# A change to a kernel

A Trainium2 kernel in raw Bass. Each change is traced through the code before it is run; then its result is given, and at the end why.

## The inputs

From the reference program:

~~~python
D_MODEL = 2048
BATCH = 1
SEQ = 512
DEPTH = 1
DEC_BATCH = 8
DEC_SEQ = 1
PAST_LEN = 4096
PAGE_SIZE = 128
GROUP_WIDTH = D_MODEL // 4
SSD_WIDTH = GROUP_WIDTH
SSD_HEAD_DIM = 64
SSD_HEADS = SSD_WIDTH // SSD_HEAD_DIM
SSD_GROUPS = 2
SSD_STATE = 64
SSD_CONV = 4
SSD_CHUNK = 128
XBC_WIDTH = SSD_WIDTH + 2 * SSD_GROUPS * SSD_STATE
S5_WIDTH = GROUP_WIDTH
S5_CH = 16
S5_GROUPS = S5_WIDTH // S5_CH
S5_STATE = 64
SC_WIDTH = GROUP_WIDTH
SC_CONV = 3
POOL_WIDTH = GROUP_WIDTH
POOL_WINDOWS = (2, 4, 8, 16)
POOL_GROUP = POOL_WIDTH // len(POOL_WINDOWS)
POOL_HIST = max(POOL_WINDOWS) - 1
N_MEM = 256
XA_HEADS = 4
XA_HEAD_DIM = D_MODEL // XA_HEADS
D_FF = 4 * D_MODEL
EPS = 1e-6
IN_SPLIT_SIZES = (SSD_WIDTH, XBC_WIDTH, SSD_HEADS, S5_WIDTH, SC_WIDTH, SC_WIDTH, SC_WIDTH, POOL_WIDTH)
IN_WIDTH = sum(IN_SPLIT_SIZES)
kernel_name = 'hymba_ssd_s5_conv_pool_step'
~~~

The reference program's inputs, by name, type and shape:

~~~text
x_prompt: float32 [1, 512, 2048]
x_sample: float32 [8, 1, 2048]
mem_prompt: float32 [1, 256, 2048]
state_ssd_conv: float32 [1, 8, 3, 768]
state_ssd: float32 [1, 8, 8, 64, 64]
state_s5_re: float32 [1, 8, 32, 64]
state_s5_im: float32 [1, 8, 32, 64]
state_sconv: float32 [1, 8, 2, 512]
state_pool: float32 [1, 8, 15, 512]
cache_mem_k: float32 [1, 8, 256, 4, 512]
cache_mem_v: float32 [1, 8, 256, 4, 512]
norm_mix_g: float32 [1, 2048]
w_in: float32 [1, 2048, 3848]
ssd_conv_w: float32 [1, 4, 768]
ssd_conv_b: float32 [1, 768]
ssd_dt_bias: float32 [1, 8]
ssd_a_log: float32 [1, 8]
ssd_d: float32 [1, 8]
s5_lam_re: float32 [1, 32, 64]
s5_lam_im: float32 [1, 32, 64]
s5_log_dt: float32 [1, 32]
s5_b_re: float32 [1, 32, 64, 16]
s5_b_im: float32 [1, 32, 64, 16]
s5_c_re: float32 [1, 32, 16, 64]
s5_c_im: float32 [1, 32, 16, 64]
s5_d: float32 [1, 512]
s5_w_glu: float32 [1, 512, 512]
s5_b_glu: float32 [1, 512]
sc_conv_w: float32 [1, 3, 512]
pool_w: float32 [1, 4, 128, 128]
pool_scale: float32 [1, 512]
mix_out_g: float32 [1, 2048]
w_out: float32 [1, 2048, 2048]
norm_xa_g: float32 [1, 2048]
norm_mem_g: float32 [1, 2048]
w_q: float32 [1, 2048, 2048]
w_k: float32 [1, 2048, 2048]
w_v: float32 [1, 2048, 2048]
w_o: float32 [1, 2048, 2048]
norm_mlp_g: float32 [1, 2048]
w_up: float32 [1, 2048, 8192]
w_down: float32 [1, 8192, 2048]
final_norm_g: float32 [2048]
~~~

## The kernel

This version passes the check below. Parts that the changes do not touch are left out, as marked.

~~~python
from contextlib import ExitStack
import numpy as np
import concourse.bass as bass
from concourse import mybir
from concourse.alu_op_type import AluOpType as ALU
F32 = mybir.dt.float32
F32R = mybir.dt.float32r
ACT = mybir.ActivationFunctionType
AX = mybir.AxisListType
P = 128
D = 2048
KT = D // P
SEQ = 512
NS = 8
TOK = SEQ + NS
HALF = TOK // 2
LAST = SEQ - HALF - P
# ... lines 18 to 26 left out
NST = 16
# ... lines 28 to 34 left out
T_KV, T_OUT, T_Q, T_O, T_MLP = 15, 31, 39, 47, 55
# ... lines 36 to 43 left out
LC = 8
NCH = SEQ // LC
NY, NU = NCH + 1 + NS, NCH + 1 + 2 * NS
S5_A = [8 + 8 * f for f in range(4)]
S5_B = [11] + [n + 2 for n in S5_A[1:]]
S5_C = [n + 3 - (n == 11) for n in S5_B]
# ... lines 50 to 55 left out
def constants():
# ... lines 57 to 67 left out
    for g, w in enumerate(POOL_W):
# ... lines 69 to 78 left out
    def __call__(self, ins, sem=None):
        sem = sem or self.own
# ... lines 81 to 94 left out
def build(nc, io, consts_ap, outs):
# ... lines 96 to 107 left out
    R_B = R_A + 2 * KT * TOK * 4
# ... lines 109 to 122 left out
    with ctx:
        def sem(name):
            return ctx.enter_context(nc.semaphore(name))
# ... lines 126 to 145 left out
        xnat = at("xnat", [P, 5, D], R_B)
        mnat = at("mnat", [P, 2, D], R_B + 32768)
        msq = at("msq", [P, D], R_B + 24576)
        grow = at("grow", [6 * KT, P], R_B + 57344)
# ... lines 150 to 179 left out
        yc = at("yc", [P, 8, NY], R_H + 4096)
        fw = at("fw", [P, P], R_H + 6432)
        turn = at("turn", [P, 2, NST, NCH], R_H + 23808)
        BU = R_B + 32768
        uc = at("uc", [P, 32, NU], BU)
        hc = at("hc", [P, 2, 4, NY], BU + 10368)
        rot = at("rot", [P, 3, 4, NCH], BU + 12704)
# ... lines 187 to 191 left out
        rho = at("rho", [P, 4, NCH], BU + 22624)
# ... lines 193 to 259 left out
        s5o = small("s5o", [P, 2, NS + 1, NST])
# ... lines 261 to 272 left out
        pTd = at("pTd", [P, 2, 258], DEAD)
        qs = at("qs", [P, 4, 48], DEAD + 2080, F32R)
        qhl = at("qhl", [48, XAD], SQT, F32R)
        lin = ctx.enter_context(nc.psum_tensor("lin", [P, 4, 512], F32))
        aux = ctx.enter_context(nc.psum_tensor("aux", [P, 4, 512], F32))
        s = Signals()
        s.cst_in = sem("cst_in")
        s.gain_in = sem("gain_in")
        s.row_tr = sem("row_tr")
        s.pair_ev = sem("pair_ev")
# ... lines 283 to 288 stand in the diff
        s.mem_in = sem("mem_in")
        s.st_in = sem("st_in")
        s.s5_in = sem("s5_in")
        s.xs_st = sem("xs_st")
        s.raw0 = sem("raw0")
        s.raw1 = sem("raw1")
        s.rawx0 = sem("rawx0")
        s.rawx1 = sem("rawx1")
        s.w_hi = sem("w_hi")
        s.w_lo = sem("w_lo")
# ... lines 299 to 323 left out
        s.s5_dv = sem("s5_dv")
# ... lines 325 to 368 left out
        s.mx_pool = sem("mx_pool")
# ... lines 370 to 428 left out
        s.dve_own = sem("dve_own")
# ... lines 430 to 439 left out
        x_in = (s.x_in0, s.x_in1, s.x_in2, s.x_in3)
# ... lines 441 to 449 left out
        def lin_tile(b):
            return lin[:, 2 * b:2 * b + 2, 0:HALF]
# ... lines 452 to 459 left out
        def dv_n(f, e):
            return 1 + 3 * f + e
# ... lines 462 to 475 left out
            if t < 20:
                return (C_C, C_HV, C_B)[(t - 8) % 3] + P * ((t - 8) // 3)
            return C_POOL + P * (t - 20) if t < 24 else C_XBC + P * (t - 24)
        def stored(t):
            return 4 <= t < 8 or t >= 24
        def staged(t):
            n = t - 4 if t < 8 else t - 20
            return n, (sqt[:], ssq[:])[n] if n < 2 else stg[:, n % 2, :]
        ctx.enter_context(nc.allow_non_contiguous_dma(reason="small parameters and states"))
# ... lines 485 to 496 stand in the diff
                if pos >= 2:
                    sp.wait_ge(s.w_hi, pos - 1)
                    sp.wait_ge(s.w_lo, 2)
                slot = FIRST[pos]
                sp.dma_start(raw[:, pos % 2, :].rearrange("p (k n) -> p k n", n=P),
                             kp(io["w_in"])[:, 8 * (slot % 2):8 * (slot % 2) + 8,
                                            C_U5 + P * (slot // 2):C_U5 + P * (slot // 2) + P]).then_inc(raw_rdy[pos % 2], 16)
            def load(T, slot, src, shape):
                sp.wait_ge(s.w_hi, 4 * T + (slot - 1))
                sp.wait_ge(s.w_lo, 4 * T + (slot - 1))
                dst = raw[:, slot % 2, :].rearrange("p (k n) -> p k n", n=shape)
                sp.dma_start(dst, src).then_inc(raw_rdy[slot % 2], 16)
            def load_kv(g, src):
                n = 4 * T_KV + g
                if g < 2 or g >= 4 * KVX + 2:
                    sp.wait_ge(s.w_hi, n - 1)
                    sp.wait_ge(s.w_lo, n - 1)
                elif g >= 4:
                    sp.wait_ge(s.w_hi, n - 3)
                    sp.wait_ge(s.w_lo, n - 3)
                dst, ready, _ = kv_raw(g)
                sp.dma_start(dst.rearrange("p (k n) -> p k n", n=512), src).then_inc(ready, 16)
            def load_pair(T, w, col, k0=0, turned=0):
                load_slots(T, w, col, range(4), k0, turned)
            def load_slots(T, w, col, slots, k0=0, turned=0):
                for slot in slots:
                    load(T, slot, kp(w)[:, bass.ds(k0 + 8 * ((slot + turned) % 2), 8), bass.ds(col + P * (slot // 2), P)], P)
# ... lines 524 to 532 stand in the diff
            load_first(3)
            dma(ones[:], consts_ap[:, 128:256], s.cst2_in)
            dma(causal[:], consts_ap[:, 256:384], s.cst2_in)
            dma(mks[:], consts_ap[:, 384:496], s.cst2_in)
            dma(dwt[:], kp(io["w_in"])[:, :, C_DT:C_DT + NH], s.cst2_in)
            dma(dtb[:, 0:1], io["ssd_dt_bias"].rearrange("(h a) -> h a", a=1), s.cst2_in)
            dma(dtb[:, 1:2], io["ssd_a_log"].rearrange("(h a) -> h a", a=1), s.cst2_in)
            for T in range(1, 15):
                if T == 13:
                    sp.wait_ge(s.s5_y, 4)
                    for i in range(2):
                        sp.dma_start(mnat[:, i, :], io["mem"][P * i:P * i + P, :]).then_inc(s.mem_in, 16)
# ... lines 545 to 547 left out
            for m, w in enumerate(("w_v", "w_k")):
# ... lines 549 to 553 left out
            def load_piece(hd, i):
                n = 16 * hd + i
                kv, b = i // NS, i % NS
                if n >= 4:
                    j = n - 4
                    if (j % 16) < NS:
                        sp.wait_ge(s.ss_ev, NS * (j // 16) + j % 16 + 1)
                    else:
                        sp.wait_ge(s.spv, 2 * (j // 16) + (j % 16 - NS) // 4 + 1)
                else:
                    sp.wait_ge(s.split_lo, 32 + 16)
                src = io["cache_k" if kv == 0 else "cache_v"][b].rearrange("(m p) n -> p m n", p=P)
                sp.dma_start(piece[:, n % 4, :, :], src[:, :, XAD * hd:XAD * hd + XAD]).then_inc(pc_in[n % 4], 16)
# ... lines 567 to 598 left out
            with sp.Fori(2, 8) as p:
                load_pair(p + T_O, io["w_o"], 256 * p)
            with sp.Fori(0, N_CHUNK) as c:
                with sp.Fori(0, 8) as p:
                    load_pair(16 * c + p + T_MLP, io["w_up"], 2048 * c + 256 * p)
                with sp.Fori(0, 8) as p:
                    load_pair(16 * c + p + (T_MLP + 8), io["w_down"], 256 * p, 16 * c)
            for c in range(4):
                sp.wait_ge(s.f_nat, taken(5 * c + 5, True))
                sp.wait_ge(s.f_dve, taken(5 * c + 5, False))
                w = slice(512 * c, 512 * c + 512)
                dma(outs["y_prompt"].rearrange("(t p) n -> p t n", p=P)[:, :, w], ynat[:, 0:4, w], s.out_st)
                dma(outs["y_sample"][:, w], ynat[0:NS, 4, w], s.out_st)
            sp.wait_ge(s.out_st, 16 * N_OUT)
        @block.gpsimd
        def _(pool):
# ... lines 615 to 629 left out
            def input_weights(f):
                w = slice(4 * f, 4 * f + 4)
                if f == 0:
                    pool.wait_ge(s.s5_dv, 1)
# ... lines 634 to 644 left out
            for n in range(8, 52):
                lo_unit(2 + n // 4, n % 4)
                if n - 3 in S5_A[0:3]:
                    input_weights(S5_A.index(n - 3) + 1)
# ... lines 649 to 662 left out
        def _(act):
            step = Steps(act, s.act_own)
            def hi_units(first, last, T0=T_KV):
                for g in range(first, last):
                    slot, n = g % 4, 4 * T0 + g
                    src, ready, count = kv_raw(n - 4 * T_KV)
                    act.wait_ge(ready, count)
                    act.wait_ge(s.pe_unit, n - 3)
                    act.activation(whi[:, slot, :], src, ACT.Copy).then_inc(s.w_hi, 1)
            def hi_first(pos):
                act.wait_ge(raw_rdy[pos % 2], 16 * (pos // 2 + 1))
                act.activation(whi[:, FIRST[pos], :], raw[:, pos % 2, :], ACT.Copy).then_inc(s.w_hi, 1)
            def hi_turn(T):
                hi_slots(T, range(4))
            def hi_slots(T, slots):
                for slot in slots:
                    late = not isinstance(T, int) or T > T_KV
                    act.wait_ge(raw_rdy[slot % 2], 32 * T + 16 * (slot // 2 + 1) - (16 * KVX if late else 0))
                    act.wait_ge(s.pe_unit, 4 * T + (slot - 3))
                    act.activation(whi[:, slot, :], raw[:, slot % 2, :], ACT.Copy).then_inc(s.w_hi, 1)
# ... lines 683 to 692 stand in the diff
                rows(20 + 16 * i, 16, io[g].rearrange("(i h) n -> i (h n)", h=2))
            rows(52, 24, io["ssd_conv_w"].rearrange("j (k p) -> (j k) p", p=P))
            rows(76, 6, io["ssd_conv_b"].rearrange("(k p) -> k p", p=P))
            rows(82, 12, io["sc_conv_w"].rearrange("j (k p) -> (j k) p", p=P))
            for i, g in enumerate(("s5_d", "s5_b_glu", "pool_scale")):
                rows(94 + 4 * i, 4, io[g].rearrange("(k p) -> k p", p=P))
            def x_hi(k):
                act.wait_ge(s.x_ev, k + 1)
                act.activation(xh[:, k, :], xT[:, k, :], ACT.Copy, scale=gains[:, 0, k:k + 1]).then_inc(s.split_hi, 1)
            def x_squares(m):
                c, t = m // 4, m % 4
# ... lines 704 to 709 stand in the diff
                               accum_out=xss[0:n, t, c:c + 1]).then_inc(s.sq_done, 1)
                if t == 3:
                    for r in (slice(0, 4), slice(32, 32 + NS)):
                        act.activation(xsr[r, c, :], xnat[r, 4, w], ACT.Square, accum_out=xss[r, 4, c:c + 1]).then_inc(s.row_sq, 1)
            hi_first(0)
            act.wait_ge(s.row_tr, 1)
            step(act.activation(gains[:].rearrange("p a b -> p (a b)"), lin[:, 0, 0:96], ACT.Copy))
            def parameters():
                act.wait_ge(s.row_tr, 2)
                t = lin[:, 2, 0:106]
# ... lines 720 to 726 left out
            def root(n):
                act.wait_ge(s.inv_done, n + 1)
                t = rT[:, 0:5] if n <= 4 else rB[:]
                act.activation(t, t, ACT.Sqrt).then_inc(s.r_ready, 1)
            for k in range(KT):
# ... lines 732 to 744 left out
                if k == 13:
                    root(0)
# ... lines 747 to 772 left out
            for i, g in enumerate(("s5_b_re", "s5_b_im")):
                dma(bnat[:, i, :, :], io[g].rearrange("(i h) n k -> (h n) i k", h=2), s.s5_in)
            for i, g in enumerate(("s5_c_re", "s5_c_im")):
# ... lines 776 to 779 left out
            for i, g in enumerate(("state_s5_re", "state_s5_im")):
# ... lines 781 to 801 left out
            for i in range(LC):
                if i == 4:
                    hi_slots(3, (1,))
                dma(uc[16 * i:16 * i + 16, :, 0:NCH], lanes(su2)[:, :, NCH * (LC - 1 - i):NCH * (LC - i)], s.uc_in)
            dma(uc[112:128, :, NCH + 1:NY], lanes(su2)[:, :, SEQ:TOK], s.uc_in)
            dma(uc[0:16, :, NY:NU], lanes(su2)[:, :, SEQ:TOK], s.uc_in)
            def s5_weights(f):
                act.wait_ge(s.s5_mm, mm_n(f, 1))
                for c in range(2):
                    act.activation(etw[:, c, :, :].rearrange("p a b -> p (a b)"), aux[:, c, :], ACT.Copy).then_inc(s.s5_ac, 1)
                act.wait_ge(s.s5_mm, mm_n(f, 2))
                act.wait_ge(s.fp_st, 16 * (f + 1))
                act.activation(fw[:], aux[:, 2, 0:P], ACT.Copy).then_inc(s.s5_ac, 1)
                act.wait_ge(s.s5_ac, ac_n(f, 3))
                dma(fpad[f][:, 112:240], fw[:], s.fp_st)
# ... lines 817 to 822 left out
            def s5_rows_out(f):
                if f >= 1:
                    act.wait_ge(s.ys_st, 144 * f)
                for i in range(2):
                    act.wait_ge(s.s5_mm, mm_n(f, 4 + i))
                    act.activation(yc[:, i:8:2, :], aux[:, 2 + i, 0:4 * NY].rearrange("p (a b) -> p a b", a=4),
                                   ACT.Copy).then_inc(s.s5_ac, 1)
                act.wait_ge(s.s5_ac, ac_n(f, 5))
                for j in range(LC):
                    dma(lanes(ysd[f])[:, :, NCH * j:NCH * j + NCH], yc[16 * j:16 * j + 16, :, 0:NCH], s.ys_st)
                dma(lanes(ysd[f])[:, :, SEQ:TOK], yc[0:16, :, NCH + 1:NY], s.ys_st)
# ... lines 834 to 838 left out
            def s5_act(n):
                for at_, what in ((S5_A, s5_weights), ([m + 1 for m in S5_A], s5_toeplitz),
                                  (S5_C, s5_rows_out), ([m + 1 for m in S5_C], s5_rows_in)):
                    if n in at_:
                        what(at_.index(n))
# ... lines 844 to 876 left out
            for T in range(3, T_KV + 1):
                if T < T_KV:
                    hi_s5(T)
                else:
                    hi_units(0, 4)
# ... lines 882 to 895 left out
            hi_units(4, 6)
# ... lines 897 to 907 left out
            hi_units(6, 7)
# ... lines 909 to 911 left out
            for i in range(6):
                act.wait_ge(s.cv_acc, i + 1)
                act.activation(xc[:, i, :], xc[:, i, :], ACT.Silu).then_inc(s.cv_act, 1)
                for g in ((i - 1, i) if i in (1, 3) else ()):
                    act.wait_ge(s.glu_mm, g + 1)
                    act.activation(halves(sig[:, g, :]), aux[:, 2 * (g % 2):2 * (g % 2) + 2, 0:HALF],
                                   ACT.Sigmoid, bias=c4[:, 2, g:g + 1]).then_inc(s.glu_sig, 1)
                hi_units(7 + i, 8 + i)
            act.wait_ge(s.dt_done, 1)
            for j, rows in enumerate((sde[:, 0:8], dtw[:, 2, SEQ:TOK])):
                dma(dscr[64 * j:64 * j + 64].rearrange("(b h) -> h b", h=8), rows, s.ss_st)
            hi_units(13, 14)
            hi_units(14, 18)
# ... lines 925 to 930 left out
            for j in range(4):
# ... lines 932 to 940 left out
                if j >= 1:
                    hi_units(17 + j, 18 + j)
# ... lines 943 to 945 left out
            def norm_squares(j, ready, count):
                act.wait_ge(ready, count)
                for i in range(4):
                    act.wait_ge(s.ss_done, KT + 4 * j + max(i - 1, 0))
                    act.activation((sqt, hsq)[i % 2][:], y[:, 4 * NORM_ORDER[j] + i, :], ACT.Square).then_inc(s.sq_done, 1)
            norm_squares(0, s.glu_y, 1)
            hi_units(21, 22)
            for f in range(2):
                rows = slice(64 * f, 64 * f + 64)
                dma(hs[rows, :, :], io["state_ssd"].rearrange("b h (p n) -> (b h) p n", n=64)[:, 32 * f:32 * f + 32, :],
                    s.ss_s)
# ... lines 957 to 979 stand in the diff
            hi_units(47, 49)
            def sample_rows(step_):
                if step_ == 0:
                    act.wait_ge(s.ss_y, 1)
                    for f in range(2):
                        dma(yscr.rearrange("b h p -> (b h) p")[:, 32 * f:32 * f + 32], y64[64 * f:64 * f + 64, :], s.ss_yst)
                elif step_ == 1:
                    for f in range(2):
                        dma(outs["s_ssd"].rearrange("b h (p n) -> (b h) p n", n=64)[:, 32 * f:32 * f + 32, :],
# ... lines 989 to 992 left out
            for hd in range(NH):
# ... lines 994 to 1001 left out
                    act.activation(zt[:, i % 2, :], zt[:, i % 2, :], ACT.Silu).then_inc(s.z_act, 1)
                hi_units(49 + 2 * hd, 51 + 2 * hd - (hd == 7))
                if 1 <= hd <= 4:
                    sample_rows(hd - 1)
                if hd == 3:
                    kv_store(5)
            norm_squares(3, s.y_fin, 1)
            hi_units(64, 65)
            def mix_hi(k):
# ... lines 1011 to 1018 stand in the diff
            kv_store(7)
            for k in OUT_ORDER[8:12]:
                mix_hi(k)
            hi_units(67, 68)
            for i in range(2):
                act.wait_ge(kv_out[i], 16 * 4)
            for i in range(4):
                act.wait_ge(s.mixn, 12 + i + 1)
                mix_hi(i)
# ... lines 1028 to 1035 left out
            for j, n in enumerate(("re", "im")):
# ... lines 1037 to 1064 left out
            root(5)
# ... lines 1066 to 1072 left out
            for hd in range(XAH):
# ... lines 1074 to 1078 left out
                for tt in range(4):
                    n = 4 * hd + tt
                    if not last:
                        hi_units(W + tt, W + tt + 1, T_Q)
# ... lines 1083 to 1093 left out
                if not last:
                    hi_units(W + 4, W + 5, T_Q)
# ... lines 1096 to 1098 left out
                if not last:
                    hi_units(W + 5, W + 6, T_Q)
                    act.wait_ge(s.pv, 4 * hd + 4)
                    load_values(hd + 1)
                    hi_units(W + 6, W + 8, T_Q)
# ... lines 1104 to 1111 left out
            root(6)
# ... lines 1113 to 1144 left out
            for m, (c, t) in enumerate(turned_units):
# ... lines 1146 to 1151 left out
        def _(pe):
            step = Steps(pe, s.pe_own)
            def out_unit(T, i, half, t, hi, lo, ready, order):
# ... lines 1155 to 1159 left out
                if ready is None or i == 1:
                    ks.sort(key=lambda x: x[1])
                for n, f in ks:
                    k = order[n]
                    if ready is not None and i == 0 and f == 0:
                        pe.wait_ge(ready[0], ready[1] + (n + 1))
                    wh = whi[:, slot, P * (k % 8):P * (k % 8) + P]
                    wl = wlo[:, slot, P * (k % 8):P * (k % 8) + P]
                    for part, (w, m) in enumerate(((wh, hi), (wh, lo), (wl, hi))):
                        mm = pe.matmul(lin[:, 2 * i + f, 0:HALF], w, m[:, k, HALF * f:HALF * f + HALF],
                                       start=(n == 0 and part == 0), stop=(n == KT - 1 and part == 2))
                mm.then_inc(s.pe_unit, 1)
            def out_tile(T, i, t, hi, lo, ready, order=range(KT)):
                for half in range(2):
                    out_unit(T, i, half, t, hi, lo, ready, order)
            def pair(T, t, hi, lo, ready=None, order=range(KT)):
                out_tile(T, 0, t, hi, lo, ready, order)
                out_tile(T, 1, t + 1, hi, lo, ready, order)
# ... lines 1178 to 1189 left out
                mm.then_inc(s.stat_mm, 1)
            def statistics(n, count, bank):
                pe.wait_ge(s.ss_done, count)
                for f in range(2):
                    mm = pe.matmul(aux[:, bank + f, 0:HALF], ones[:], ssq[:, HALF * f:HALF * f + HALF],
                                   start=True, stop=True)
                mm.then_inc(s.stat_mm, 1)
            pe.wait_ge(s.cst_in, 16)
            for k in range(KT + 2):
                if k < KT:
# ... lines 1200 to 1205 stand in the diff
                    if k >= 2:
                        pe.wait_ge(s.split_lo, k - 1)
                    b, w = 2 * (k % 2), slice(P * k, P * k + P)
                    pe.transpose(aux[:, b, 0:P], xnat[:, 0, w], idn[:])
                    pe.transpose(aux[:, b, P:2 * P], xnat[:, 1, w], idn[:])
                    pe.transpose(aux[:, b, 2 * P:HALF], xnat[0:4, 4, w], idn[0:4, 0:4])
                    pe.transpose(aux[:, b + 1, 0:P], xnat[:, 2, w], idn[:])
                    pe.transpose(aux[:, b + 1, P:P + LAST], xnat[0:LAST, 3, w], idn[0:LAST, 0:LAST])
                    pe.transpose(aux[:, b + 1, P + LAST:HALF], xnat[32:32 + NS, 4, w], idn[32:32 + NS, 32:32 + NS]).then_inc(s.x_tr, 1)
                    if k == 0:
                        pe.wait_ge(s.gain_in, 16 * 8)
                        pe.transpose(lin[:, 0, 0:96], grow[:], idn[0:96, 0:96]).then_inc(s.row_tr, 1)
                if k == KT:
                    pe.wait_ge(s.r_ready, 1)
                    pe.wait_ge(s.split_lo, KT - 1)
                    for o, r, t in ((aux[:, 0, 0:P], slice(0, P), 0), (aux[:, 0, P:2 * P], slice(0, P), 1),
                                    (aux[:, 0, 2 * P:HALF], slice(0, 4), 4), (aux[:, 1, 0:P], slice(0, P), 2),
                                    (aux[:, 1, P:P + LAST], slice(0, LAST), 3),
                                    (aux[:, 1, P + LAST:HALF], slice(32, 32 + NS), 4)):
                        mm = pe.matmul(o, rT[r, t:t + 1].to_broadcast([r.stop - r.start, P]), idn[r, r], start=True, stop=True)
                    mm.then_inc(s.stat_mm, 1)
                def first_products(kk, i, parts):
# ... lines 1228 to 1230 left out
                    for part in parts:
                        w, m = ((wh, xh), (wh, xl), (wl, xh))[part]
                        for f in range(2):
                            mm = pe.matmul(lin[:, 2 * i + f, 0:HALF], w, m[:, kk, HALF * f:HALF * f + HALF],
# ... lines 1235 to 1258 left out
            for i in range(4):
                for f in range(2):
                    for j in range(4):
                        kk = 4 * i + j
                        mm = pe.matmul(aux[32 * j:32 * j + 32, 2 + f, 0:HALF], dw32[:, kk, :], xT[:, kk, HALF * f:HALF * f + HALF],
# ... lines 1264 to 1266 left out
            def s5_weights(f):
                pe.wait_ge(s.pool_own, 1 + 6 * (f + 1))
                pe.wait_ge(s.s5_dv, dv_n(f, 1))
                for c in range(2):
                    for i in range(4):
                        mm = pe.transpose(aux[:, c, P * i:P * i + P], eb[:, c, i, :, :].rearrange("p a b -> p (a b)"), idn[:])
                mm.then_inc(s.s5_mm, 1)
                if f >= 1:
                    pe.wait_ge(s.s5_ac, ac_n(f - 1, 5))
                for i in range(4):
                    for c in range(2):
                        mm = pe.matmul(aux[32 * i:32 * i + 32, 2, 0:P],
                                       bexp[:, c, 4 * f + i, :, :].rearrange("p a b -> p (a b)"),
                                       ca[:, c, i, 0:LC, :].rearrange("p a b -> p (a b)"), start=(c == 0), stop=(c == 1))
                mm.then_inc(s.s5_mm, 1)
            def s5_sums(f):
                pe.wait_ge(s.s5_ac, ac_n(f, 2))
                pe.wait_ge(s.uc_in, 160)
                for i in range(4):
                    for c in range(2):
                        for hh in range(2):
                            r = 64 * hh
                            mm = pe.matmul(aux[r:r + 64, c, NU * i:NU * i + NU], etw[:, c, i, r:r + 64],
# ... lines 1290 to 1296 stand in the diff
                    o = [aux[:, 2 + half, NY * i:NY * i + NY] for half in range(2)]
                    for half in range(2):
                        g = 2 * i + half
                        pe.matmul(o[half], tw[:, g, :], uc[:, 8 * f + g, 0:NY], start=True, stop=False)
                    for c in range(2):
                        for half in range(2):
                            r = 64 * half
                            mm = pe.matmul(o[half], ca[r:r + 64, c, i, 1:LC + 1, :].rearrange("p a b -> p (a b)"),
                                           hc[r:r + 64, c, i, :], start=False, stop=(c == 1))
                            if i == 3 and c == 1:
                                mm.then_inc(s.s5_mm, 1)
            def kv_units(first, last):
                for g in range(first, last):
                    b, u = g // 8, g % 8
                    if u == 0:
                        pe.wait_ge(s.tile_free, O_KV + b - 1)
                    slot = u % 4
                    pe.wait_ge(s.w_lo, 4 * T_KV + g + 1)
                    for j in range(2):
                        kk = 2 * u + j
                        wh, wl = whi[:, slot, 512 * j:512 * j + 512], wlo[:, slot, 512 * j:512 * j + 512]
                        for m in range(2):
                            for n, (a, w) in enumerate(((memh, wh), (meml, wh), (memh, wl))):
                                mm = pe.matmul(lin[:, 2 * (b % 2) + m, :], a[:, kk, P * m:P * m + P], w,
                                               start=(kk == 0 and n == 0), stop=(kk == KT - 1 and n == 2))
                    mm.then_inc(s.pe_unit, 1)
# ... lines 1323 to 1333 left out
            def o_part(i, half, first, last):
# ... lines 1335 to 1339 left out
                for k in range(first, last):
# ... lines 1341 to 1344 left out
                    for part, (w, m) in enumerate(((wh, oh), (wh, ol), (wl, oh))):
                        for f in range(2):
                            mm = pe.matmul(lin[:, 2 * i + f, 0:HALF], w, m[:, k, HALF * f:HALF * f + HALF],
# ... lines 1348 to 1454 left out
            for f in range(2):
                mm = pe.matmul(aux[0:NH, 2 + f, 0:HALF], mks[:, 4:12], dtp[:, HALF * f:HALF * f + HALF], start=True, stop=True)
# ... lines 1457 to 1480 left out
            def mem_turn(g):
                if g == 0:
                    pe.wait_ge(s.mem_in, 32)
                    pe.wait_ge(s.pl_ev, 4)
                for k in range(4 * g, 4 * g + 4):
                    if k >= 4:
                        pe.wait_ge(s.mem_lo, k - 3)
                    for i in range(2):
                        mm = pe.transpose(aux[:, k % 4, P * i:P * i + P], mnat[:, i, P * k:P * k + P], idn[:])
                    mm.then_inc(s.mem_tr, 1)
# ... lines 1491 to 1496 stand in the diff
                for f in range(2):
                    mm = pe.matmul(aux[:, f, 0:HALF], plw[:, i, :], halves(pt[:, i % 2, 0:TOK])[:, f, :],
                                   start=True, stop=True)
                mm.then_inc(s.pl_mm, 1)
            for n in range(4, 52):
                for at_, what in ((S5_A, s5_weights), (S5_B, s5_sums), (S5_C, s5_rows), (POOL_AT, pool_products),
                                  (MEM_AT, mem_turn)):
                    if n in at_:
                        what(at_.index(n))
                w_in_unit(n)
            pe.wait_ge(s.mem_lo, KT)
            kv_units(0, 6)
            pe.wait_ge(s.glu_act, 4)
            pe.wait_ge(s.glu_in, 32)
            for i in range(4):
                if i == 2:
                    kv_units(6, 7)
                if i >= 2:
                    pe.wait_ge(s.glu_sig, i - 1)
                for f in range(2):
                    for k in range(4):
                        mm = pe.matmul(aux[:, 2 * (i % 2) + f, 0:HALF], wglu[:, k, P * i:P * i + P],
                                       y[:, 4 + k, HALF * f:HALF * f + HALF], start=(k == 0), stop=(k == 3))
                mm.then_inc(s.glu_mm, 1)
            kv_units(7, 14)
            pe.wait_ge(s.glu_sig, 4)
            pe.wait_ge(s.dt_done, 1)
            for c in range(NC):
                for j, row in enumerate((2, 5, 3)):
# ... lines 1526 to 1541 left out
            kv_units(14, 15)
            for j in range(4):
                if j >= 2:
                    kv_units(13 + j, 14 + j)
# ... lines 1546 to 1550 left out
            kv_units(17, 20)
            pe.wait_ge(s.tm_ev, 3)
            kv_units(20, 22)
            pe.wait_ge(s.ea_act, 4)
            token_sums(1, KT + 4)
            kv_units(22, 24)
            token_spread(1)
            kv_units(24, 26)
            pe.wait_ge(s.mixn, 4)
            token_sums(2, KT + 8)
            kv_units(26, 28)
            token_spread(2)
            kv_units(28, 30)
            pe.wait_ge(s.mixn, 8)
            token_sums(3, KT + 12)
            for c in range(NC):
# ... lines 1567 to 1569 left out
                kv_units(30 + 3 * c, 31 + 3 * c)
# ... lines 1571 to 1576 left out
                kv_units(31 + 3 * c, 33 + 3 * c)
# ... lines 1578 to 1587 left out
            kv_units(42, 46)
            for hd in range(NH):
                j, i, hh = hd % 4, hd // 2, hd % 2
                if 1 <= hd < NH - 1:
                    running_sums(hd + 1)
                kv_units(46 + 2 * hd - (hd == 7), 48 + 2 * hd - max(0, hd - 5))
                if hh == 0 and i >= 2:
                    pe.wait_ge(s.y_ev, i - 1)
                pe.wait_ge(s.g_ev, hd + 1)
                for c in range(NC):
                    o = aux[64 * hh:64 * hh + 64, 2 + i % 2, CH * c:CH * c + CH]
                    mm = pe.matmul(o, xdt[:, c, HD * hd:HD * hd + HD], gm[:, hd % 2, CH * c:CH * c + CH],
                                   start=True, stop=(c == 0))
                    if c > 0:
# ... lines 1602 to 1613 stand in the diff
            for c in range(2):
                pe.transpose(aux[:, 1, P * c:P * c + P], s5o[:, c, 0:NS, :].rearrange("p j i -> p (j i)"), idn[:])
                mm = pe.transpose(aux[0:NST, 1, 256 + P * c:256 + P * c + P], s5o[:, c, NS, :], idn[:])
            mm.then_inc(s.ps_tr, 1)
            pe.wait_ge(s.y_ev, 4)
            token_sums(4, KT + 16)
            kv_units(63, 64)
            token_spread(4)
            out_tile(T_OUT, 0, O_OUT, mixh, mixl, (s.split_lo, KT), OUT_ORDER)
            pe.wait_ge(s.mixn, 16)
# ... lines 1624 to 1664 left out
            for m, (c, t) in enumerate(turned_units):
# ... lines 1666 to 1681 left out
        def _(v):
            step = Steps(v, s.dve_own)
            def tt(out, a, b, op, sm=None):
                step(v.tensor_tensor(out, a, b, op), sm)
            def ts(out, a, s1, s2=None, op0=ALU.mult, op1=None, sm=None):
                if op1 is None:
# ... lines 1688 to 1692 left out
            def cp(out, a, sm=None):
                step(v.tensor_copy(out, a), sm)
            def inverse(n, width, bank):
                v.wait_ge(s.stat_mm, stat_n(n))
                ts(halves(rB[:]), aux[:, bank:bank + 2, 0:HALF], 1.0 / width, EPS, ALU.mult, ALU.add)
# ... lines 1698 to 1703 left out
            v.wait_ge(s.gain_in, 16 * 8)
            step(v.memset(xss[:].rearrange("p t c -> p (t c)"), 0.0))
            cp(prow[0:20, :].rearrange("r (h n) -> r h n", h=2), pair2[:].unsqueeze(2).to_broadcast([20, 2, 64]), s.pair_ev)
            def x_bank(k):
                return aux[:, 2 * (k % 2):2 * (k % 2) + 2, 0:HALF]
# ... lines 1709 to 1731 left out
            cp(halves(rB[:]), aux[:, 0:2, 0:HALF])
# ... lines 1733 to 1757 left out
            step(v.memset(hc[:].rearrange("p a b c -> p (a b c)"), 0.0))
# ... lines 1759 to 1762 left out
            cp(halves(dtp[:]), aux[:, 2:4, 0:HALF], s.dt_ev)
# ... lines 1764 to 1808 left out
            tt(halves(dtr[:]), aux[0:NH, 2:4, 0:HALF], halves(rB[0:NH, :]), ALU.mult, s.dt_ev)
# ... lines 1810 to 1854 left out
            for hh in range(2):
                r = slice(64 * hh, 64 * hh + 64)
                src = aux[r, 0:2, :].rearrange("p c (i h k) -> p c i h k", h=2, k=16)[:, :, :, hh, :]
                cp(c2[r, :, :, :], src, s.s5_dv if hh else None)
            so = s5o[:, :, 0:NS, :].rearrange("p c b i -> p c i b")
            sa, st_ = (s5p[:, 1 + i, :].unsqueeze(2).to_broadcast([P, NST, NS]) for i in range(2))
            t = etmp[:, :, 0:NS]
            def state_steps():
                tt(so[:, 0], h0[:, 0, :, :], sa, ALU.mult)
                tt(t, h0[:, 1, :, :], st_, ALU.mult)
                tt(so[:, 0], so[:, 0], t, ALU.subtract)
                tt(so[:, 1], h0[:, 0, :, :], st_, ALU.mult)
                tt(t, h0[:, 1, :, :], sa, ALU.mult)
                tt(so[:, 1], so[:, 1], t, ALU.add)
# ... lines 1869 to 1876 left out
                tt(o1, m, o1, signs[1], sm)
            def s5_weights(f):
                w = slice(4 * f, 4 * f + 4)
                if f >= 1:
                    v.wait_ge(s.s5_mm, mm_n(f - 1, 5))
                if f == 0:
                    v.wait_ge(s.su_st, 64)
                a = [apow[:, i, w, :].unsqueeze(3).to_broadcast([P, 4, LC + 1, 16]) for i in range(2)]
                c = [c2[:, i, w, :].unsqueeze(2).to_broadcast([P, 4, LC + 1, 16]) for i in range(2)]
                product((ca[:, 0], ca[:, 1]), c, a, None, ctmp[:], (ALU.add, ALU.subtract), s.s5_dv)
# ... lines 1887 to 1892 stand in the diff
                v.wait_ge(s.s5_mm, mm_n(f, 3))
                bank = aux[:, 0:2, 0:4 * NU].rearrange("p c (i n) -> p c i n", i=4)
                br, bi = bank[:, 0, :, 0:NCH], bank[:, 1, :, 0:NCH]
                tt(vr, br, c, ALU.mult)
                tt(t, bi, sn, ALU.mult)
                tt(vr, vr, t, ALU.add)
# ... lines 1899 to 1906 stand in the diff
                hr, hi = hc[:, 0, :, 1:NCH + 1], hc[:, 1, :, 1:NCH + 1]
                tt(hr, vr, c, ALU.mult)
                tt(t, vi, sn, ALU.mult)
                tt(hr, hr, t, ALU.subtract)
# ... lines 1911 to 1919 stand in the diff
                stt(y[:, 4 + f, 0:SEQ].rearrange(kj, j=LC), u5[:, f, 0:SEQ].rearrange(kj, j=LC), c4[:, 1, f:f + 1],
                    y5[:, 0:SEQ].rearrange(jk, j=LC), ALU.mult, ALU.add)
                stt(y[:, 4 + f, SEQ:TOK], u5[:, f, SEQ:TOK], c4[:, 1, f:f + 1], y5[:, SEQ:TOK],
                    ALU.mult, ALU.add, s.s5_y)
            def mem_rows(g):
                if g == 0:
                    v.wait_ge(s.row_sq, 10)
                    ts(rmem[:, 2:4], rmem[:, 0:2], 1.0 / D, EPS, ALU.mult, ALU.add)
                    step(v.reciprocal(rmem[:, 2:4], rmem[:, 2:4]), s.mem_inv)
                for k in range(4 * g, 4 * g + 4):
# ... lines 1930 to 1942 left out
            def softplus(part):
                z, e, z2, dt = hsq[0:NH, :], sqt[0:NH, :], ssq[0:NH, :], sqt[0:NH, :]
                if part == 0:
                    v.wait_ge(s.dt_act, 2)
                    ts(z, e, 2.0, None, ALU.add)
                    step(v.reciprocal(z, z))
                if part == 1:
                    tt(z, z, e, ALU.mult)
                    tt(z2, z, z, ALU.mult)
                    ts(dt, z2, 1.0 / 17, 1.0 / 15, ALU.mult, ALU.add)
                if part >= 1:
                    for k in ((13, 11), (9, 7, 5), (3, 1))[part - 1]:
                        tt(dt, dt, z2, ALU.mult)
                        ts(dt, dt, 1.0 / k, None, ALU.add)
                if part == 3:
                    tt(dt, dt, z, ALU.mult)
                    ts(dtr[:], dtr[:], 0.0, None, ALU.max)
                    stt(dtr[:], dt, 2.0, dtr[:], ALU.mult, ALU.add)
# ... lines 1961 to 1971 left out
            def pool_rows(i, w):
# ... lines 1973 to 1976 left out
                for d in range(i + 1):
                    sh, lo = 1 << d, PH - (w - (2 << d))
                    tt(dst[:, lo:n], src[:, lo:n], src[:, lo - sh:n - sh], ALU.add)
                    src, dst = dst, (b if dst is a else a)
# ... lines 1981 to 1985 left out
                tt(o[:, 0:16], o[:, 0:16], u[:, PH:PH + 16], ALU.subtract)
                tt(o[:, SEQ:TOK], plS[:, i, :], u[:, n:n + NS], ALU.add)
                stt(o[:, SEQ:TOK], o[:, SEQ:TOK], 1.0 / w, u[:, n:n + NS], ALU.mult, ALU.subtract, s.mx_pool)
            def pool_out(i):
                v.wait_ge(s.pl_mm, i + 1)
                ts(halves(y[:, 12 + i, :]), aux[:, 0:2, 0:HALF], c4[:, 3, i:i + 1], sm=s.pl_ev)
            s5_weights(0)
            for n in range(4, 52):
                if n == 4:
                    v.wait_ge(s.xs_st, 64)
# ... lines 1996 to 2007 stand in the diff
                    mem_rows(MEM_AT.index(n - 1))
                if n - 1 in POOL_AT:
                    pool_out(POOL_AT.index(n - 1))
                if n % 2 == 1:
                    tile = 4 + n // 2
                    evict_u(tile)
                    if 8 <= tile < 20 and (tile - 8) % 3 == 1:
                        short_conv((tile - 8) // 3)
                    if 20 <= tile < 24:
# ... lines 2017 to 2024 stand in the diff
            ts(dtb[:, 2:3], dtb[:, 2:3], -1.0)
            ts(dtw[:, 1, :], dtr[:], dtb[:, 2:3])
            cp(sde[:, 0:8], dtw[:, 1, SEQ:TOK])
            one = ones[0:NH, 0:CH]
            for c in range(NC):
                w = slice(CH * c, CH * c + CH)
                step(v.tensor_tensor_scan(dtw[:, 3, w], one, dtw[:, 1, w], 0.0, ALU.mult, ALU.add),
                     s.dt_ask if c == 3 else None)
            cp(dtw[:, 2, :], dtr[:])
            for i in range(6):
# ... lines 2035 to 2102 left out
            for c in range(NC):
# ... lines 2104 to 2106 left out
                for g in range(2):
                    r, w = slice(64 * g, 64 * g + 64), slice(256 * g, 256 * g + 256)
# ... lines 2109 to 2118 left out
            def g_pre(hd):
# ... lines 2120 to 2122 left out
                for c in range(NC):
                    w = slice(CH * c, CH * c + CH)
# ... lines 2125 to 2149 left out
                    v.wait_ge(s.z_act, i + 1)
                    tt(y[:, i, 0:SEQ], y[:, i, 0:SEQ], zt[:, i % 2, 0:SEQ], ALU.mult)
                    cp(zs[:, i, :], zt[:, i % 2, SEQ:TOK], s.z_use)
            v.wait_ge(s.y_mm, NH + 1)
            for i in range(4):
                o = y[:, i, SEQ:TOK]
                stt(o, xc[:, i, SEQ:TOK], c4[:, 0, i:i + 1], aux[:, 2, NS * i:NS * i + NS], ALU.mult, ALU.add)
                tt(o, o, zs[:, i, :], ALU.mult, s.y_fin if i == 3 else None)
            norm_sum(3)
            def mix_lo(n):
# ... lines 2160 to 2168 stand in the diff
            for g in range(2):
                for i in (2 * g, 2 * g + 1):
                    cp(pst[:, i, :], aux[:, 0, P * i + 64 * g:P * i + 64 * g + 64], s.ps_ev if i == 3 else None)
            for n in range(4, 8):
                mix_lo(n)
            norm_apply(3)
            for n in range(8, KT):
                mix_lo(n)
            v.wait_ge(s.ps_tr, 2)
            cp(ocv[:].rearrange("r (a b) p -> r a (b p)", a=2), aux[0:11, 0:2, 0:384])
# ... lines 2179 to 2181 left out
            def residual_pair(T, m, n, lo, g, done=(2, 4), final=False):
                for i in range(2):
# ... lines 2184 to 2187 left out
                    if lo is not None:
# ... lines 2189 to 2191 left out
                    if n is not None:
                        v.wait_ge(s.sq_done, (4 * KT if lo is None else 0) + n + (i + 1))
# ... lines 2194 to 2331 left out
            for m, (c, t) in enumerate(turned_units):
# ... lines 2333 to 2338 left out
_IN = {
    "x_prompt": (SEQ, D), "x_sample": (NS, D), "mem_prompt": (NMEM, D), "state_ssd_conv": (24, 768),
    "state_ssd": (NS, NH, 4096), "state_s5_re": (NS, D), "state_s5_im": (NS, D), "state_sconv": (16, GW),
    "state_pool": (NS * PH, GW), "cache_mem_k": (NS, NMEM, D), "cache_mem_v": (NS, NMEM, D),
    "norm_mix_g": (D,), "w_in": (D, IN_W), "ssd_conv_w": (4, 768), "ssd_conv_b": (768,), "ssd_dt_bias": (NH,),
# ... lines 2344 to 2346 left out
    "pool_scale": (GW,), "mix_out_g": (D,), "w_out": (D, D), "norm_xa_g": (D,), "norm_mem_g": (D,),
    "w_q": (D, D), "w_k": (D, D), "w_v": (D, D), "w_o": (D, D), "norm_mlp_g": (D,), "w_up": (D, DFF),
    "w_down": (DFF, D), "final_norm_g": (D,),
# ... lines 2350 to 2365 left out
    arrays, io = {}, {}
# ... lines 2367 to 2369 left out
        io[_SHORT.get(name, name)] = nc.dram_tensor("in_" + name, shape, mybir.dt.from_np(a.dtype), kind="ExternalInput").ap()
# ... lines 2371 to 2376 left out
~~~

## The check

Each version is built for the chip and then run in the instruction-level simulator with its race detector on. The run must end, and the outputs must be finite and agree with the reference within bounds. A version can fail by a data race, a semaphore race, a deadlock, NaN or inf, wrong values, a read of memory that it has not written, or a refusal by the build. The simulator fills memory that was never written with NaN and refuses most reads of bytes that still belong to an earlier tile.

## Change 1, to the kernel above

~~~diff
--- before.py
+++ after.py
@@ -283,6 +283,7 @@
         s.par_ev = sem("par_ev")
         s.par_in = sem("par_in")
         s.x_in0 = sem("x_in0")
+        s.x_in0b = sem("x_in0b")
         s.x_in1 = sem("x_in1")
         s.x_in2 = sem("x_in2")
         s.x_in3 = sem("x_in3")
@@ -485,12 +486,13 @@
         block = ctx.enter_context(nc.Block())
         @block.sync
         def _(sp):
-            def load_tokens(c):
-                w = slice(512 * c, 512 * c + 512)
-                sp.dma_start(xnat[:, 0:2, w], io["x_prompt"][0:2 * P, w].rearrange("(t p) n -> p t n", p=P)).then_inc(x_in[c], 16)
-                sp.dma_start(xnat[:, 2, w], io["x_prompt"][HALF:HALF + P, w]).then_inc(x_in[c], 16)
-                sp.dma_start(xnat[0:LAST, 3, w], io["x_prompt"][HALF + P:SEQ, w]).then_inc(x_in[c], 16)
-            load_tokens(0)
+            def load_tokens(c, w=None, ready=None):
+                ready = ready or x_in[c]
+                w = slice(512 * c, 512 * c + 512) if w is None else w
+                sp.dma_start(xnat[:, 0:2, w], io["x_prompt"][0:2 * P, w].rearrange("(t p) n -> p t n", p=P)).then_inc(ready, 16)
+                sp.dma_start(xnat[:, 2, w], io["x_prompt"][HALF:HALF + P, w]).then_inc(ready, 16)
+                sp.dma_start(xnat[0:LAST, 3, w], io["x_prompt"][HALF + P:SEQ, w]).then_inc(ready, 16)
+            load_tokens(0, slice(0, 256))
             sp.dma_start(xnat[0:4, 4, :], io["x_prompt"][2 * P:HALF, :]).then_inc(x_in[0], 16)
             sp.dma_start(xnat[32:32 + NS, 4, :], io["x_sample"]).then_inc(x_in[0], 16)
             def load_first(pos):
@@ -524,9 +526,10 @@
             def dma(out, in_, sm):
                 sp.dma_start(out, in_).then_inc(sm, 16)
             load_first(0)
+            load_tokens(0, slice(256, 512), s.x_in0b)
             load_first(1)
-            sp.wait_ge(s.x_in0, 80)
             load_tokens(1)
+            sp.wait_ge(s.x_in0b, 48)
             load_tokens(2)
             load_tokens(3)
             load_first(2)
@@ -683,10 +686,10 @@
             def dma(out, in_, sm):
                 act.dma_start(out, in_).then_inc(sm, 16)
             dma(idn[:], consts_ap[:, 0:128], s.cst_in)
+            for i, g in enumerate(("norm_mix_g", "mix_out_g", "norm_xa_g", "norm_mem_g", "norm_mlp_g", "final_norm_g")):
+                dma(grow[KT * i:KT * i + KT, :], io[g].rearrange("(k p) -> k p", p=P), s.gain_in)
             dma(pair2[0:16, :], io["s5_log_dt"].rearrange("(i h) -> i h", h=2), s.gain_in)
             dma(pair2[16:20, :], io["ssd_d"].rearrange("(i h) -> i h", h=2), s.gain_in)
-            for i, g in enumerate(("norm_mix_g", "mix_out_g", "norm_xa_g", "norm_mem_g", "norm_mlp_g", "final_norm_g")):
-                dma(grow[KT * i:KT * i + KT, :], io[g].rearrange("(k p) -> k p", p=P), s.gain_in)
             def rows(at_, n, src):
                 dma(prow[at_:at_ + n, :], src, s.par_in)
             for i, g in enumerate(("s5_lam_re", "s5_lam_im")):
@@ -704,6 +707,8 @@
                 w, n = slice(512 * c, 512 * c + 512), (LAST if t == 3 else P)
                 if t == 0:
                     act.wait_ge(x_in[c], 16 * (5 if c == 0 else 3))
+                    if c == 0:
+                        act.wait_ge(s.x_in0b, 48)
                 if m >= 2:
                     act.wait_ge(s.sq_done, m - 1)
                 act.activation(xsq[0:n, m % 2, :], xnat[0:n, t, w], ACT.Square,
@@ -957,23 +962,22 @@
                 dma(r64[rows, 0:32], zscr.rearrange("b (h p) -> (b h) p", h=NH)[:, 32 * f:32 * f + 32], s.ss_in)
                 for j in range(2):
                     dma(s64[rows, j:j + 1], dscr[64 * j:64 * j + 64].rearrange("(p a) -> p a", a=1), s.ss_in)
-            hi_units(22, 24)
+            hi_units(22, 25)
             root(1)
             norm_squares(1, s.tile_free, 20)
-            hi_units(24, 27)
+            hi_units(25, 29)
             kv_store(1)
             load_rows(0, 5)
             root(2)
             norm_squares(2, s.pl_ev, 4)
-            hi_units(27, 30)
+            hi_units(29, 33)
             load_rows(5, 11)
             root(3)
-            hi_units(30, 32)
             load_rows(11, 16)
             kv_store(2)
             load_z(0)
             load_z(1)
-            hi_units(32, 40)
+            hi_units(33, 40)
             kv_store(3)
             hi_units(40, 47)
             kv_store(4)
@@ -1011,8 +1015,8 @@
                 act.activation(mixh[:, k, :], y[:, k, :], ACT.Copy).then_inc(s.split_hi, 1)
             for k in OUT_ORDER[0:4]:
                 mix_hi(k)
+            root(4)
             hi_units(65, 67)
-            root(4)
             for k in OUT_ORDER[4:8]:
                 mix_hi(k)
             kv_store(6)
@@ -1200,6 +1204,8 @@
                     if k % 4 == 0:
                         pe.wait_ge(x_in[k // 4], 48 if k else 80)
                     if k == 2:
+                        pe.wait_ge(s.x_in0b, 48)
+                    if k == 2:
                         pe.wait_ge(s.par_in, 16 * N_ROWS)
                         pe.wait_ge(s.pair_ev, 1)
                         pe.transpose(lin[:, 2, 0:106], prow[:], idn[0:106, 0:106]).then_inc(s.row_tr, 1)
@@ -1290,7 +1296,7 @@
                                            uc[:, 8 * f + 2 * i + hh, :], start=True, stop=True)
                 mm.then_inc(s.s5_mm, 1)
             def s5_rows(f):
-                pe.wait_ge(s.s5_dv, dv_n(f, 3))
+                pe.wait_ge(s.s5_dv, dv_n(f, 2))
                 pe.wait_ge(s.s5_ac, ac_n(f, 3))
                 pe.wait_ge(s.tw_in, 128 * (f + 1))
                 for i in range(4):
@@ -1491,6 +1497,7 @@
             def pool_products(i):
                 if i == 0:
                     pe.wait_ge(s.pl_in, 16)
+                    pe.wait_ge(s.s5_dv, dv_n(3, 3))
                 pe.wait_ge(s.mx_pool, i + 1)
                 if i >= 1:
                     pe.wait_ge(s.pl_ev, i)
@@ -1602,12 +1609,12 @@
                         mm = pe.matmul(o, hst[:, c, HD * hd:HD * hd + HD], cj[:, j, CH * c:CH * c + CH],
                                        start=False, stop=True)
                 mm.then_inc(s.y_mm, 1)
-            kv_units(60, 63)
             pe.wait_ge(s.ss_yin, 16)
             pe.wait_ge(s.y_ev, 3)
             for i in range(4):
                 mm = pe.transpose(aux[:, 2, NS * i:NS * i + NS], yrow[:, P * i:P * i + P], idn[0:NS, 0:NS])
             mm.then_inc(s.y_mm, 1)
+            kv_units(60, 63)
             pe.wait_ge(s.g_pre, 8)
             for i in range(4):
                 mm = pe.transpose(aux[:, 0, P * i:P * i + P], hst[:, NC, P * i:P * i + P], idn[:])
@@ -1887,6 +1894,7 @@
             def s5_states(f):
                 w = slice(4 * f, 4 * f + 4)
                 c, sn = turn[:, 0, w, :], turn[:, 1, w, :]
+                o = so[:, :, w, :]
                 vr, vi, t = (rot[:, i, :, :] for i in range(3))
                 cp(rho[:], s5p[:, 6, w].unsqueeze(2).to_broadcast([P, 4, NCH]))
                 step(v.memset(rho[:, :, 0:1], 0.0))
@@ -1899,8 +1907,6 @@
                 tt(vi, bi, c, ALU.mult)
                 tt(t, br, sn, ALU.mult)
                 tt(vi, vi, t, ALU.subtract)
-                o = so[:, :, w, :]
-                tt(o, bank[:, :, :, NY:NU], o, ALU.add, s.s5_dv)
                 for x in (vr, vi):
                     x = x.rearrange("p a b -> p (a b)")
                     step(v.tensor_tensor_scan(x, rho[:].rearrange("p a b -> p (a b)"), x, 0.0, ALU.mult, ALU.add))
@@ -1911,9 +1917,12 @@
                 tt(hi, vr, sn, ALU.mult)
                 tt(t, vi, c, ALU.mult)
                 tt(hi, hi, t, ALU.add)
-                cp(s5o[:, :, NS, w], hc[:, :, :, NCH])
                 for i in range(2):
                     cp(hc[:, i, :, NCH + 1:NY], h0[:, i, w, :], s.s5_dv if i else None)
+                if f == 0:
+                    state_steps()
+                cp(s5o[:, :, NS, w], hc[:, :, :, NCH])
+                tt(o, bank[:, :, :, NY:NU], o, ALU.add, s.s5_dv)
             def s5_y(f):
                 v.wait_ge(s.y5_in, 16 * f + 16)
                 jk, kj = "p (j k) -> p k j", "p (k j) -> p k j"
@@ -1996,12 +2005,10 @@
                     doubling(turn, 3, range(3))
                 if n in (6, 7, 8):
                     doubling(turn, 3, (n - 3,))
-                if n == 9:
-                    state_steps()
                 if n in S5_B:
                     s5_states(S5_B.index(n))
-                if n - 1 in S5_C[0:3]:
-                    s5_weights(S5_C.index(n - 1) + 1)
+                if n in S5_C[0:3]:
+                    s5_weights(S5_C.index(n) + 1)
                 if n - 3 in S5_C:
                     s5_y(S5_C.index(n - 3))
                 if n - 1 in MEM_AT:
@@ -2017,8 +2024,8 @@
                         pool_rows(tile - 20, POOL_W[tile - 20])
                 if n == 11:
                     soft_ask()
-                if n in (20, 24, 28, 32):
-                    softplus(n // 4 - 5)
+                if n in (20, 27, 28, 31):
+                    softplus((20, 27, 28, 31).index(n))
             mem_rows(3)
             v.wait_ge(s.mem_r, 1)
             step(v.memset(smx[:, 15:16], 0.0), s.s5_fin)
@@ -2160,9 +2167,11 @@
                 k = OUT_ORDER[n]
                 v.wait_ge(s.split_hi, KT + n + 1)
                 tt(mixl[:, k, :], y[:, k, :], mixh[:, k, :].bitcast(F32), ALU.subtract, s.split_lo)
-            for n in range(4):
-                mix_lo(n)
+            mix_lo(0)
+            mix_lo(1)
             token_inverse(4)
+            mix_lo(2)
+            mix_lo(3)
             evict_kv(7)
             v.wait_ge(s.ps_tr, 1)
             cp(os5[:].rearrange("p a b -> p (a b)"), aux[:, 1, :])
~~~

### Trace

1. Hunks in order.
 - New semaphore `x_in0b`. `load_tokens(0)` is split into columns 0:256 (`x_in0`) and 256:512 (`x_in0b`), and the SP wait is moved.
 - Gain DMAs on ACT are reordered on `gain_in`.
 - `x_squares` gains a wait.
 - ACT `hi_units` ranges 22..40 are regrouped around `root(1..3)`.
 - `root(4)` goes ahead of `hi_units(65, 67)`.
 - PE gains an `x_in0b` wait at k=2.
 - `s5_rows` waits `dv_n(f, 2)`, and `pool_products(0)` waits `dv_n(3, 3)`.
 - `kv_units(60, 63)` moves behind the yrow transposes (aux bank 2).
 - DVE: in `s5_states` the read of aux banks 0 and 1 and `state_steps` move to the end.
 - DVE: `s5_weights(f+1)` comes one n earlier, softplus parts run at 20, 27, 28, 31, and `token_inverse(4)` follows two `mix_lo`.

2. Token split. `x_in0` receives three DMAs for columns 0:256 and two row DMAs, 5*16 = 80, equal to `48 if k else 80`. `x_in0b` receives three, 48. PE k=0 and 1 read columns 0:128 and 128:256, and k=2 starts at column 256 behind `pe.wait_ge(s.x_in0b, 48)`. Row block 4 (`xnat[0:4, 4, :]`) arrives whole on `x_in0`. ACT's first square of c=0 reads all 512 columns behind both waits, and t=1..3 follow on the same queue. Can SP stall before issuing the second half? `load_first(0)` has no wait since pos < 2. `load_tokens(1)` without its old wait writes columns 512:1024, which no other printed transfer writes, and its readers wait `x_in[1]`. Full counts are awaited everywhere, as the Trainium skill on DMA asks. Closed.

3. Gain reorder: eight DMAs either way, and readers wait `16 * 8`, so an order inside the set is immaterial.

4. S5 signal counts. `dv_n(f, e) = 1 + 3f + e`. The c2 copy gives 1 and weights(0) gives 2 = dv_n(0,1). Then in states(0) the second `cp(hc[...], h0...)` gives 3 = dv_n(0,2), and `tt(o, bank...)` gives 4 = dv_n(0,3). Weights(1) gives 5 = dv_n(1,1). Totals are unchanged, but the meanings of e=2 and e=3 are exchanged. `s5_rows` reads `hc`: columns 1..64 and 65..72 are written before increment e=2, and column 0 comes from the memset. So `dv_n(f, 2)` covers the read.

5. Who relied on the bank read being over? Banks 0 and 1 are next written by PE `s5_weights(f+1)`, which waits `dv_n(f + 1, 1)`, later on DVE than `tt(o, bank...)`. `s5_rows` itself writes banks 2 and 3, while DVE reads 0 and 1. The PSUM page of the Trainium skill makes a conflict only of one bank and quadrant, so this overlap is legal. After f=3 there is no further weights call. `pool_products` writes `aux[:, f]`, banks 0 and 1, and has the new wait `dv_n(3, 3)` = 13, the last increment, given by DVE at n=34. `mem_turn(0)` waits `pl_ev` 4, later still. Waits on `s5_dv` in the left-out ACT and Pool lines cannot be checked.

6. `state_steps` moved from n=9 to states(0) at n=11. It writes all 16 groups of `so`, and the f=0 `tt(o, ..., o)` comes right after, so the sum has its base. Groups 4..15 are first updated at n=18, 26, 34. Its name `t` is the outer `etmp` slice; the local `t` of `s5_states` does not reach it, and the printed loop that rebinds outer `t` stands at the end of the body. `h0` is only read. Column `cp(s5o[:, :, NS, w], hc[:, :, :, NCH])` reads `hc` while PE reads it, with the next `hc` write at n=18 on the same engine. `step` chains own completions. Could `etmp` share bytes with a buffer another engine fills after dv_n(0,2), such as `yc` at R_H+4096? The `etmp` allocation is left out, so this stays open and is not counted as a finding. The printed overlay `mnat` on `uc`/`hc`/`rot` waits `s5_y` 4, after all of it.

7. Weights one n earlier: S5_C = [13, 21, 29, 37], so DVE at n=13, 21, 29. Weights(1) waits `mm_n(0, 5)`, given by PE `s5_rows(0)` before unit 13. Would PE reach there while DVE waits? Units 8..11 are evicted at DVE n=9 and 11, so the two lin halves allow unit 12, and `s5_rows(0)` needs dv_n(0,2) from n=11 plus ACT work. DVE owes PE nothing in between. The wait also protects `ca` from overwrite while PE reads it. n=21 and 29 repeat the pattern.

8. Softplus. Parts keep their order 0..3 and the scratch is `hsq`, `sqt`, `ssq`. Added work between parts 0 and 1 is n=25..27, with `s5_states(2)` at 26 using `rot`, `rho`, `hc`. `short_conv` falls at n=11, 17, 23, 29, in the same gaps as before. `s5_y(2)` at n=32 now follows part 3 instead of preceding it. `pool_rows` starts at n=33. Nothing printed reuses the scratch inside the new gaps.

9. ACT regrouping. `hi_units` for g waits pe_unit 60+g-3, meaning kv unit g-4 complete. g=24 before `root(1)` needs unit 20; PE runs `kv_units(20, 22)` before `token_sums(1, ...)`, so there is no cycle. g=28 before `root(2)` needs unit 24, which follows `token_spread(1)` (root(1), already past) and precedes `token_sums(2, ...)`. Unit 24 also waits the eviction of block 1, which `kv_store(1)` needs anyway. g=32 before `root(3)` needs unit 28, behind `token_spread(2)` with root(2) past, and ahead of `token_sums(3, ...)`. The ranges 22..24, 25..28, 29..32, 33..39 cover every g once. Only `load_rows` comes later than before, and whether Pool's lo work needs those rows sooner stands in left-out lines.

10. Tail. PE reached unit 59 before the moved lines (hd=7: 59 to 60). The yrow transposes write aux bank 2, evicted under `y_ev` 3. Does `ss_yin` depend on units 60..62? `ss_y` is awaited by ACT at hd=1, before unit 53's hi copy, so that chain has begun long before; its final load stands in left-out lines. `norm_squares(3)` needs `y_fin`, hence y_mm NH+1, now given sooner. `hi_units(64, 65)` needs unit 60, which PE issues directly after.

11. `root(4)` needs `inv_done` 5. DVE reaches `token_inverse(4)` after `mix_lo(0)` and `mix_lo(1)`, whose `mix_hi` calls precede `root(4)`. PE's `token_sums(4, ...)` needs units through 62 only, whose hi copies ended at hd=7. hi 65 and 66 are not needed before it, and `token_spread(4)` follows unit 63, also copied. No cycle appears.

12. No fault follows from the printed lines. The riskiest new access is DVE's late read of aux banks 0 and 1 in `tt(o, bank[...])`, closed by `pe.wait_ge(s.s5_dv, dv_n(3, 3))` and by `dv_n(f, 1)` in the weights. The remaining doubt is a left-out alias of `etmp` or a left-out waiter, which would show as a race. A pass is forecast.

Verdict before the run: it passes the check (chance of passing: 75 in 100).

### Result

The version passed the check. It also gave the right result on a Trainium2 chip.

## Why change 1 passed

A near version failed with a data race:

~~~text
PsumBankConflict: PSUM bank conflict (core 0): PE WRITE(aux) and the earlier DVE READ(aux) both use PSUM bank 4, partitions 0-31, and nothing orders them: the earlier instruction is DVE instruction #367 and engine PE is only synchronized with DVE instructions through #365.
Prior Instruction I-12723 : DVE TensorTensor wait:S[dve_own]>=283 out=[dt.float32@s5o_178_set+12:[[288, 128], [144, 2], [1, 4], [16, 8]]] in=[dt.float32@aux_set+73:[[2048, 128], [512, 2], [81, 4], [1, 8]], dt.float32@s5o_178_set+12:[[288, 128], [144, 2], [1, 4], [16, 8]]] op=AluOpType.add  update:S[s5_dv]++1
[cut]
~~~

From that version to this one:

~~~diff
--- before.py
+++ after.py
@@ -1498,4 +1498,5 @@
                 if i == 0:
                     pe.wait_ge(s.pl_in, 16)
+                    pe.wait_ge(s.s5_dv, dv_n(3, 3))
                 pe.wait_ge(s.mx_pool, i + 1)
                 if i >= 1:
~~~

The tightest place is DVE's moved read of aux banks 0 and 1, `tt(o, bank[:, :, :, NY:NU], o, ALU.add, s.s5_dv)`. In the earlier kernel it came before the `hc` writes, so `s5_rows` waiting on `dv_n(f, 3)` also put it before PE's later writes there. Now it is last in `s5_states`, and `s5_rows` waits only `dv_n(f, 2)`.

For f = 0..2 the next PE writer of those banks, `s5_weights(f+1)`, waits `dv_n(f + 1, 1)`, a later DVE increment. For f = 3 no weights call follows. The next printed writer is `pool_products(0)`, which now waits `dv_n(3, 3)` = 13.

The near version lacks only that line. Its message names a DVE read at aux+73 (NY = 73, step NU = 81) into s5o+12, which is group slice 12:16, f = 3. PE was synchronised through #365, and the read is #367. By the printed order those fit the second `hc` copy, which gives `dv_n(3, 2)`, then the `s5o` column copy, then the add.

The deciding rule is in the message and the PSUM page: two engines on one bank and quadrant must be ordered. The checker and chip both passed the version with the line.

The trace in hindsight. The forecast was right. Step 5 decided it, with the changed meanings counted in step 4.

Step 2 is false in "which no other printed transfer writes": the two row DMAs also write columns 512:1024, in block 4, while `load_tokens(1)` writes blocks 0 to 3, so the bytes are disjoint. Step 6 is inexact in "comes right after": `cp(s5o[:, :, NS, w], hc[:, :, :, NCH])` stands between `state_steps()` and the add, but it writes row NS, which `so` does not hold, so the base is intact. Step 9 is false in "Only `load_rows` comes later": `root(1)`, `root(2)` and `root(3)` now follow g = 24, 28 and 32, formerly 23, 26 and 29. Step 11 is false in "ended at hd=7": `hi_units(61, 63)` copies 62 at hd = 6.

Steps 5, 6, 9 and 10 left doubts in left-out lines (waiters, `etmp`, Pool's rows, `ss_yin`). The passing runs showed no fault from them.

To carry over. When a PSUM read moves behind the increment that a later wait names, find the next writer of that bank on the other engine after every trip, the last one included, and check that its wait covers the moved read.
